# A change to a kernel

A Trainium2 kernel in raw Bass. Each change is traced through the code before it is run; then its result is given, and at the end why.

## The inputs

From the reference program:

~~~python
D_MODEL = 1024
BATCH = 1
SEQ = 512
DEPTH = 2
DEC_BATCH = 1
DEC_SEQ = 64
PAST_LEN = 512
CHUNK = 64
N_MIXERS = 2
N_SSD_LAYERS = (DEPTH + 1) // 2
N_CMLP_LAYERS = DEPTH // 2
SSD_D_INNER = 2 * D_MODEL
SSD_HEAD_DIM = 64
SSD_HEADS = SSD_D_INNER // SSD_HEAD_DIM
SSD_GROUPS = 8
SSD_STATE = 128
SSD_CONV = 4
SSD_CONV_DIM = SSD_D_INNER + 2 * SSD_GROUPS * SSD_STATE
SSD_IN_DIM = SSD_D_INNER + SSD_CONV_DIM + SSD_HEADS
CM_BLOCK = 128
CM_WIDTH = 2 * D_MODEL
CM_GROUPS = 8
FFN_HIDDEN = 4 * D_MODEL
DN_ALPHA = (2 * DEPTH) ** 0.25
DN_BETA = (8 * DEPTH) ** -0.25
LN_EPS = 1e-5
kernel_name = "hybrid_ssd_chunk_gmlp_streaming_step"
_drawn_inputs = setup_inputs
def setup_inputs(seed: int = 0) -> dict:
    key = jax.random.key(seed)
    ks = jax.random.split(key, 32)
    f32 = jnp.float32
    def nrm(k, shape, scale):
        return jax.random.normal(k, shape, f32) * scale
    nS, nC = N_SSD_LAYERS, N_CMLP_LAYERS
    dt0 = jnp.exp(jax.random.uniform(ks[8], (nS, SSD_HEADS), f32, np.log(1e-3), np.log(1e-1)))
    dt_bias = dt0 + jnp.log(-jnp.expm1(-dt0))
    return {
        "x_prompt": nrm(ks[0], (BATCH, SEQ, D_MODEL), 1.0),
        "x_sample": nrm(ks[1], (DEC_BATCH, DEC_SEQ, D_MODEL), 1.0),
        "state_ssm": nrm(ks[2], (nS, DEC_BATCH, SSD_HEADS, SSD_HEAD_DIM, SSD_STATE), 0.5),
        "state_conv": nrm(ks[3], (nS, DEC_BATCH, SSD_CONV - 1, SSD_CONV_DIM), 1.0),
        "ssd_w_in": nrm(ks[4], (nS, D_MODEL, SSD_IN_DIM), D_MODEL ** -0.5),
        "ssd_conv_w": nrm(ks[5], (nS, SSD_CONV, SSD_CONV_DIM), SSD_CONV ** -0.5),
        "ssd_conv_b": nrm(ks[6], (nS, SSD_CONV_DIM), 0.02),
        "ssd_dt_bias": dt_bias,
        "ssd_a_log": jnp.log(jax.random.uniform(ks[9], (nS, SSD_HEADS), f32, 1.0, 16.0)),
        "ssd_d": 1.0 + nrm(ks[10], (nS, SSD_HEADS), 0.1),
        "ssd_norm_w": 1.0 + nrm(ks[11], (nS, SSD_D_INNER), 0.02),
        "ssd_w_out": nrm(ks[12], (nS, SSD_D_INNER, D_MODEL), SSD_D_INNER ** -0.5 * DN_BETA),
        "cm_w_in": nrm(ks[13], (nC, D_MODEL, 2 * CM_WIDTH), D_MODEL ** -0.5),
        "cm_b_in": nrm(ks[14], (nC, 2 * CM_WIDTH), 0.02),
        "cm_ln_g": 1.0 + nrm(ks[15], (nC, CM_WIDTH), 0.02),
        "cm_ln_b": nrm(ks[16], (nC, CM_WIDTH), 0.02),
        "cm_w_s": nrm(ks[17], (nC, CM_GROUPS, CM_BLOCK, CM_BLOCK), CM_BLOCK ** -0.5),
        "cm_b_s": 1.0 + nrm(ks[18], (nC, CM_GROUPS, CM_BLOCK), 0.1),
        "cm_w_out": nrm(ks[19], (nC, CM_WIDTH, D_MODEL), CM_WIDTH ** -0.5 * DN_BETA),
        "ffn_w1": nrm(ks[20], (DEPTH, D_MODEL, FFN_HIDDEN), D_MODEL ** -0.5),
        "ffn_w2": nrm(ks[21], (DEPTH, FFN_HIDDEN, D_MODEL), FFN_HIDDEN ** -0.5 * DN_BETA),
        "ln1_g": 1.0 + nrm(ks[22], (DEPTH, D_MODEL), 0.02),
        "ln1_b": nrm(ks[23], (DEPTH, D_MODEL), 0.02),
        "ln2_g": 1.0 + nrm(ks[24], (DEPTH, D_MODEL), 0.02),
        "ln2_b": nrm(ks[25], (DEPTH, D_MODEL), 0.02),
    }
def setup_inputs(seed=0):
    import zlib
    import numpy as np
    out = dict(_drawn_inputs(seed))
    spreads = {}
    factors = {'ssd_norm_w': 7.215, 'cm_ln_g': 2.752, 'cm_ln_b': 2.901}
    for name, (base, spread) in spreads.items():
        noise = np.random.default_rng([zlib.crc32(name.encode()), seed]).standard_normal(out[name].shape)
        drawn = base * np.exp(spread * noise) if base else spread * noise
        out[name] = __import__('jax').numpy.asarray(drawn.astype(out[name].dtype))
    for name, factor in factors.items():
        out[name] = (out[name] * factor).astype(out[name].dtype)
    return out
~~~

## The kernel

This version passes the check below. Parts that the changes do not touch are left out, as marked.

~~~python
from contextlib import ExitStack
from functools import partial
import concourse.bass as bass
from concourse import mybir
F32 = mybir.dt.float32
F32R = mybir.dt.float32r
ALU = mybir.AluOpType
ACT = mybir.ActivationFunctionType
P = 128
D = 1024
KT = D // P
TP, TS = 512, 64
# ... lines 13 to 20 left out
GROUPS, HPG, HD, NST = 8, 4, 64, 128
# ... lines 22 to 27 left out
NTOK = 5
V_BANK = [2, 4, 5, 6, 7]
V2_AT = 16 * T - 4 * NTOK * P
# ... lines 31 to 34 left out
EARLY = 2
U_E = U_FFN0 + 64
U_V = U_E + EARLY
U_U = U_V + 16
U_CMOUT = U_U + 16 - EARLY
# ... lines 40 to 42 left out
PV_GRP = PV_CONV + GROUPS * 20
PV_BU = PV_GRP + GROUPS * 4
PV_LN = PV_BU + 16
PV_DTB = PV_LN + 4 * 16
PV_ALOG = PV_DTB + 1
PV_CMG = PV_ALOG + 1
PV_CMB = PV_CMG + 16
# ... lines 50 to 57 left out
def slot_turn(u):
    return (u if u < U_V else u - 16) // 2
def gate_unit(k):
    return U_E + k if k < EARLY else U_U + k - EARLY
FFN_BLOCKS = [("up", 0), ("up", 1), ("down", 0), ("up", 2), ("down", 1), ("up", 3), ("down", 2), ("down", 3)]
class Semaphores:
    def __init__(self, sem):
# ... lines 65 to 117 left out
        self.h_ready = sem("h_ready")
        self.gate_ready = sem("gate_ready")
        self.sq_ready = sem("sq_ready")
        self.sq_sum = sem("sq_sum")
        self.ms_done = sem("ms_done")
        self.ms_ln = sem("ms_ln")
        self.rms_ready = sem("rms_ready")
        self.yn_f = sem("yn_f")
        self.yn_hi = sem("yn_hi")
        self.yn_lo = sem("yn_lo")
        self.ctail_ready = sem("ctail_ready")
        self.tail_out = sem("tail_out")
        self.hid_ready = sem("hid_ready")
        self.hid_hi = sem("hid_hi")
        self.hid_lo = sem("hid_lo")
        self.res_ready = sem("res_ready")
        self.stat_zero = sem("stat_zero")
        self.sum1_ready = sem("sum1_ready")
        self.sqr_ready = sem("sqr_ready")
        self.sqr_b_ready = sem("sqr_b_ready")
        self.sum2_ready = sem("sum2_ready")
        self.half_done = sem("half_done")
        self.res_half = sem("res_half")
        self.ext_hi = sem("ext_hi")
        self.ext_lo = sem("ext_lo")
        self.xt_hi = sem("xt_hi")
        self.xt_lo = sem("xt_lo")
        self.d_sums = sem("d_sums")
        self.d_msq = sem("d_msq")
        self.d_mean = sem("d_mean")
        self.d_var = sem("d_var")
        self.d_ln = sem("d_ln")
        self.d_rstd = sem("d_rstd")
        self.d_mr = sem("d_mr")
        self.gain_ready = sem("gain_ready")
        self.cd_ready = sem("cd_ready")
        self.t_ready = sem("t_ready")
        self.rl_ready = sem("rl_ready")
        self.rn_scaled = sem("rn_scaled")
# ... lines 157 to 162 stand in the diff
        self.xn_centred = sem("xn_centred")
        self.xn_hi = sem("xn_hi")
        self.xn_f = sem("xn_f")
        self.xn_lo = sem("xn_lo")
        self.y_out = sem("y_out")
        self.end_half = sem("end_half")
        self.end_res0 = sem("end_res0")
        self.end_res1 = sem("end_res1")
        self.end_sq = sem("end_sq")
        self.end_sum = sem("end_sum")
        self.end_sum_sq = sem("end_sum_sq")
        self.end_stat = sem("end_stat")
        self.end_msq = sem("end_msq")
        self.end_mean = sem("end_mean")
        self.end_var = sem("end_var")
        self.end_ln = sem("end_ln")
        self.end_rstd = sem("end_rstd")
        self.end_mr = sem("end_mr")
        self.end_mr_ps = sem("end_mr_ps")
        self.end_scaled = sem("end_scaled")
        self.end_centred = sem("end_centred")
        self.end_centred_pool = sem("end_centred_pool")
        self.end_affine = sem("end_affine")
        self.bb_in = sem("bb_in")
        self.ws_in = sem("ws_in")
        self.bs_in = sem("bs_in")
        self.ws_masked = sem("ws_masked")
        self.v_done = sem("v_done")
        self.v_bias = sem("v_bias")
        self.v_gelu = sem("v_gelu")
        self.v_stat = sem("v_stat")
        self.v_mv = sem("v_mv")
        self.v_ln = sem("v_ln")
        self.v_rs = sem("v_rs")
        self.v_zero = sem("v_zero")
        self.wsum_done = sem("wsum_done")
        self.wsum_ready = sem("wsum_ready")
        self.vm_ready = sem("vm_ready")
        self.sbias_ready = sem("sbias_ready")
# ... lines 202 to 209 left out
class Memory:
    def __init__(self, nc, ctx):
# ... lines 212 to 214 left out
        def put(name, shape, dt=F32, offset=None):
# ... lines 216 to 218 left out
            where = self.at if offset is None else (offset + 31) // 32 * 32
            assert where + n <= end, (name, where + n - end)
            if offset is None:
                self.at += (n + 31) // 32 * 32
            return nc.alloc_sbuf_tensor_at(name, shape, dt, offset=where)
        self.xh_ext = put("xh", [P, KT, TX], F32R)
        self.xl_ext = put("xl", [P, KT, TX], F32R)
# ... lines 226 to 235 left out
        self.pv = put("pv", [P, PV_N])
# ... lines 237 to 275 left out
        self.xr = put("xr", [P, KT, T], offset=t0)
        self.dtt = put("dtt", [P, 8, DTW], offset=y0)
        row = T * 4
        self.r = put("r", [P, KT, T], offset=t0)
# ... lines 280 to 288 left out
        self.ta = put("ta", [P, 2, T], offset=t0 + 22 * row)
        self.mean = put("mean", [P, 2, HT], offset=t0 + 24 * row)
        self.again = put("again", [P, 2, 2 * KT], offset=t0 + 25 * row)
        self.cd = put("cd", [P, 2, 2], offset=t0 + 25 * row + 128)
        self.dbias = put("dbias", [P, EARLY], offset=t0 + 25 * row + 160)
        self.v1 = put("v1", [P, 8, NTOK, P], offset=t0)
# ... lines 295 to 303 left out
        self.vm = put("vm", [P, 2, NTOK, P], offset=g0)
        g0 += 2 * NTOK * P * 4
# ... lines 306 to 313 left out
        self.vst = put("vst", [P, NTOK, 4, 6], offset=g0)
        g0 += NTOK * 4 * 6 * 4
        self.vmv = put("vmv", [P, NTOK, 2], offset=g0)
        g0 += 64
        self.vrs = put("vrs", [P, NTOK, 1], offset=g0)
        self.ps = ctx.enter_context(nc.psum_tensor("ps", [P, 8, 512], F32))
        self.acum_dram = nc.dram_tensor("acum_scratch", [HEADS, T], F32).ap()
        self.sem = S = Semaphores(lambda name: ctx.enter_context(nc.semaphore(name)))
        self.w_in = [S.w_in0, S.w_in1, S.w_in2, S.w_in3]
        self.slot_evac = [S.slot_evac0, S.slot_evac1]
# ... lines 324 to 348 left out
def pv_pair(m, n):
    at = PV_LN + 16 * n
    return m.pv[:, at:at + KT], m.pv[:, at + KT:at + 2 * KT]
def gain_bias_columns(m, n):
    at = PV_LN + 16 * n
    return m.pv[:, at:at + 2 * KT].rearrange("p (j k) -> p k j", j=2)
def gain_and_bias(m, n, k):
    at = PV_LN + 16 * n + k
    return m.pv[:, at:at + 1], m.pv[:, at + 8:at + 9]
# ... lines 358 to 361 left out
def halves(ap):
    return ap.rearrange("p (h t) -> p h t", h=2)
# ... lines 364 to 369 left out
def sync_program(sp, m, A):
    S = m.sem
# ... lines 372 to 386 left out
    for h in range(2):
        for k in range(0, KT, 2):
# ... lines 389 to 397 left out
def pool_program(pool, m, A):
    S = m.sem
    def split(u, s, arrived):
        pool.wait_ge(m.w_in[s], arrived)
        pool.tensor_tensor(m.tick[:, 1:2], m.tick[:, 0:1], m.tick[:, 0:1], ALU.add)
        pool.tensor_scalar(m.wh[:, s], m.wraw[:, s], 1.0, 1.0, ALU.mult, ALU.mult).then_inc(S.w_hi, 1)
        pool.wait_ge(S.w_hi, u + 1)
        pool.tensor_tensor(m.wl[:, s], m.wraw[:, s], m.wh[:, s], ALU.subtract).then_inc(S.w_ready, 1)
    def split_one(u):
        split(u, u % RING, 16 * (u // RING + 1))
    def run(u0, n):
        with pool.Fori(0, n) as i:
            for j in range(RING):
                u = u0 + j
                split(4 * i + u, u % RING, 16 * i + 16 * (u // RING + 1))
    def square_b6(n, u0):
        u = u0 + 6
        pool.wait_ge(m.slot_evac[u % 2], slot_turn(u) + 1)
        pool.wait_ge(S.sum2_ready, 10 * n + 5)
        r = half_of(m.r, 6, 1)
        pool.tensor_tensor(half_of(m.sqm, 0, 1), r, r, ALU.mult).then_inc(S.sqr_b_ready, 1)
    def norm(n, u0):
        split_one(u0)
        split_one(u0 + 1)
        square_b6(n, u0 - 8)
        split_one(u0 + 2)
        split_one(u0 + 3)
    pool.memset(m.tick[:, :], 0.0).then_inc(S.tick_zero, 1)
    pool.wait_ge(S.tick_zero, 1)
    pool.memset(m.ident[:, :], 0.0).then_inc(S.consts, 1)
    pool.memset(m.causal[:, :], 1.0).then_inc(S.consts, 1)
    pool.memset(m.ones[:, :], 1.0).then_inc(S.consts, 1)
    pool.memset(m.eps[:, :], EPS).then_inc(S.consts, 1)
    pool.memset(m.tokd[:, NCH - 1, :], 0.0).then_inc(S.tokd_zero, 1)
    pool.wait_ge(S.consts, 2)
    pool.affine_select(out=m.ident[:, :], in_=m.ident[:, :], compare_op=ALU.not_equal, fill=1.0, base=0,
                       pattern=[[-1, P]], channel_multiplier=1).then_inc(S.consts, 1)
    pool.affine_select(out=m.causal[:, :], in_=m.causal[:, :], compare_op=ALU.is_ge, fill=0.0, base=0,
                       pattern=[[1, P]], channel_multiplier=-1).then_inc(S.consts, 1)
    pool.wait_ge(S.w_ready, 2)
    for u in range(2, 5):
        split_one(u)
    run(5, (U_FFN0 - 5) // RING)
# ... lines 441 to 446 stand in the diff
                       pattern=[[0, 8], [1, BLK]], channel_multiplier=-1).then_inc(S.ws_masked, 1)
    run(U_E + 8, (U_FFN1 - U_E) // RING - 2)
    norm(2, U_FFN1)
    run(U_FFN1 + 4, (UNITS - U_FFN1) // RING - 1)
    for h in range(2):
        pool.wait_ge(S.end_mr, h + 1)
        for k in range(1, KT, 2):
            pool.wait_ge(S.end_scaled, 4 * h + k // 2 + 1)
            pool.tensor_tensor(m.na[:, k % 4], m.na[:, k % 4], m.mr[:, h], ALU.subtract).then_inc(S.end_centred_pool, 1)
def tensor_program(pe, m, A):
    S = m.sem
    mm = pe.matmul
    def products(out, w, k, x, start, stop):
        w_hi, w_lo = m.wh[:, w, k * P:(k + 1) * P], m.wl[:, w, k * P:(k + 1) * P]
        mm(out, w_hi, x[0], start=start, stop=False)
        mm(out, w_hi, x[1], start=False, stop=False)
        return mm(out, w_lo, x[0], start=False, stop=stop)
    def unit(u, w, turn, xh, xl, half=half_of):
        s = w % 2
        pe.wait_ge(S.w_ready, u + 1)
        wait(pe, m.slot_evac[s], turn)
        for h, k in [(h, k) for h in range(2) for k in range(KT)]:
            x = half(xh, k, h), half(xl, k, h)
            last = products(m.ps[:, 2 * s + h, 0:x[0].shape[-1]], w, k, x, k == 0, k == KT - 1)
        last.then_inc(S.gemm_done, 1)
    def run_few(u0, n, xh, xl, half=half_of):
        for u in range(u0, u0 + n):
            unit(u, u % RING, slot_turn(u), xh, xl, half=half)
    def run(u0, n, xh, xl, half=half_of):
        with pe.Fori(0, n) as i:
            for j in range(RING):
                unit(4 * i + (u0 + j), (u0 + j) % RING, 2 * i + slot_turn(u0 + j), xh, xl, half=half)
    def deferred_sums(n):
        for h in range(2):
            pe.wait_ge(S.sum1_ready, 10 * n + 8 + 2 * h)
            mm(m.ps[:, 4 + h, 0:HT], m.ones[:, :], m.s1[:, h], start=True, stop=True)
            pe.wait_ge(S.sum2_ready, 10 * n + 8 + 2 * h)
            last = mm(m.ps[:, 6 + h, 0:HT], m.ones[:, :], m.s2[:, h], start=True, stop=True)
        last.then_inc(S.d_sums, 1)
    def last_block(n, u0, xh, xl):
        run_few(u0, 6, xh, xl)
        for h in range(2):
            for u in (u0 + 6, u0 + 7):
                s = u % 2
                if h == 0:
                    pe.wait_ge(S.w_ready, u + 1)
                    pe.wait_ge(m.slot_evac[s], slot_turn(u))
                for k in range(KT):
                    last = products(m.ps[:, 2 * s + h, 0:HT], u % RING, k, (half_of(xh, k, h), half_of(xl, k, h)),
                                    k == 0, k == KT - 1)
# ... lines 497 to 512 left out
    def end_block(u0, xh, xl):
        run_few(u0, 4, xh, xl)
        for h in range(2):
            for u in range(u0 + 4, u0 + 8):
# ... lines 517 to 521 left out
                elif h == 0:
                    pe.wait_ge(m.slot_evac[s], slot_turn(u))
                if (h, u) == (1, u0 + 5):
                    end_sums_first()
                for k in range(KT):
                    last = products(m.ps[:, 2 * s + h, 0:HT], u % RING, k, (half_of(xh, k, h), half_of(xl, k, h)),
                                    k == 0, k == KT - 1)
                last.then_inc(S.gemm_done if h else S.end_half, 1)
        end_sums_second()
    def first_unit(n, u):
        s = u % 2
        for h in range(2):
            pe.wait_ge(S.xt_lo, 10 * n + 8 + 2 * h)
            if h == 0:
                pe.wait_ge(S.w_ready, u + 1)
                pe.wait_ge(m.slot_evac[s], slot_turn(u))
# ... lines 538 to 540 left out
            for k in range(KT):
                x = ext_half(m.xh_ext, k, h), ext_half(m.xl_ext, k, h)
                last = products(m.ps[:, 2 * s + h, 0:x[0].shape[-1]], u % RING, k, x, k == 0, k == KT - 1)
        last.then_inc(S.gemm_done, 1)
    def first_units():
        for step in range(KT + 4):
            for u, k in ((1, step - 4), (0, step)):
                if not 0 <= k < KT:
# ... lines 549 to 551 left out
                if u == 0:
                    if k == 0:
                        pe.wait_ge(S.w_first, 1)
                    if k == KT // 2:
                        pe.wait_ge(S.w_ready, 1)
                    pe.wait_ge(S.x_lo, k + 1)
                for h in range(2):
                    last = products(m.ps[:, 2 * u + h, 0:HT], u, k, (half_of(m.xh, k, h), half_of(m.xl, k, h)),
                                    k == 0, k == KT - 1)
                if k == KT - 1:
# ... lines 562 to 614 left out
    def group(g, even, first=False, last=False):
        def nxt(j):
            if last:
                run_few(U_WOUT + j, 1, m.hh[:, 0:8], m.hl[:, 0:8])
            else:
                u0 = U_SSD + 6 + j
                unit(6 * g + u0, (u0 + (0 if even else 6)) % RING, 3 * g + slot_turn(u0), m.xh, m.xl)
# ... lines 622 to 635 left out
        nxt(3)
        chunk_out(g, 4)
        nxt(4)
        if last:
            mean_squares(g)
        nxt(5)
    group(0, True, first=True)
    for g in range(1, GROUPS - 1):
        group(g, g % 2 == 0)
    pe.wait_ge(S.yn_lo, GROUPS // 2)
    group(GROUPS - 1, False, last=True)
    run_few(U_WOUT + 6, 2, m.hh[:, 0:8], m.hl[:, 0:8])
    pe.wait_ge(S.yn_lo, GROUPS)
    last_block(0, U_WOUT + 8, m.hh[:, 8:16], m.hl[:, 8:16])
    def ffn(layer, u0):
        n = 2 * layer
        first_unit(n, u0)
        run_few(u0 + 1, 3, m.xh_ext, m.xl_ext, ext_half)
        run(u0 + 4, 3, m.xh_ext, m.xl_ext, ext_half)
        for b, (kind, c) in enumerate(FFN_BLOCKS):
            k = 8 * (c % 2)
            if kind == "down":
                pe.wait_ge(S.hid_lo, 32 * layer + 8 * (c + 1))
                if c == 3:
                    (end_block if layer else partial(last_block, 1))(u0 + 8 * b, m.hh[:, k:k + 8], m.hl[:, k:k + 8])
                else:
                    run(u0 + 8 * b, 2, m.hh[:, k:k + 8], m.hl[:, k:k + 8])
            elif b > 1:
                run(u0 + 8 * b, 2, m.xh_ext, m.xl_ext, ext_half)
    ffn(0, U_FFN0)
    first_unit(1, U_E)
    run_few(U_E + 1, EARLY - 1, m.xh_ext, m.xl_ext, ext_half)
    def v_products(t, kp, kk):
        n = TS if t == 4 else P
        s, k = (U_V + kp) % RING, 2 * kp + kk
        out = m.ps[0:n, V_BANK[t], :]
        x_hi, x_lo = m.hh[:, k, t * P:t * P + n], m.hl[:, k, t * P:t * P + n]
        w_hi, w_lo = m.wh[:, s, kk * 512:kk * 512 + 512], m.wl[:, s, kk * 512:kk * 512 + 512]
        mm(out, x_hi, w_hi, start=(k == 0), stop=False)
# ... lines 675 to 687 stand in the diff
                elif t < 4 and k == KT - 1:
                    last.then_inc(S.v_done, 1)
    def v_block(b):
        for kp in range(4):
            pe.wait_ge(S.w_ready, 4 * b + (U_V + kp + 1))
            for t in range(NTOK):
                if kp == 0:
                    pe.wait_ge(S.v_gelu, 5 * b + (t - 4))
                for kk in range(2):
                    last = v_products(t, kp, kk)
                if kp == 3 and t < 4:
                    last.then_inc(S.v_done, 1)
            last.then_inc(S.gemm_done, 1)
    v_first()
    with pe.Fori(1, 4) as b:
        v_block(b)
    def spatial(k, j, ws):
        pe.wait_ge(S.vm_ready, k + 1)
        for t in range(4):
            mm(m.ps[:, 4 + 2 * j, t * BLK:(t + 1) * BLK], m.vm[:, j, t, :], ws, start=True, stop=True)
        mm(m.ps[:, 5 + 2 * j, 0:TS], m.vm[0:TS, j, 4, :], ws[0:TS, 0:TS], start=True, stop=True)
        mm(m.ps[:, 5 + 2 * j, TS:2 * TS], m.vm[0:TS, j, 4, :], m.ident[0:TS, 0:TS],
           start=True, stop=True).then_inc(S.mix_done, 1)
    pe.wait_ge(S.v_gelu, 5 * 3 + 1)
    run_few(gate_unit(2), 1, m.hh, m.hl)
    pe.wait_ge(S.v_gelu, 5 * 3 + 5)
    pe.wait_ge(S.ws_masked, 1)
    for b in range(2):
        last = mm(m.ps[:, 6 + b, :].rearrange("p (g t) -> p g t", t=BLK), m.ones[:, :], m.wst[:, 4 * b:4 * b + 4, :],
                  start=True, stop=True)
    last.then_inc(S.wsum_done, 1)
    for k in range(16):
        if 1 < k < 15:
            run_few(gate_unit(k + 1), 1, m.hh, m.hl)
        elif k == 15:
            pe.wait_ge(S.uv_lo, 8)
            run_few(U_CMOUT, 1, m.xh, m.xl)
        if k == 1:
            pe.wait_ge(S.wsum_ready, 1)
# ... lines 727 to 731 left out
def scalar_program(act, m, A):
    S = m.sem
    f = act.activation
    act.dma_start(m.xr[:, 0:2], A["x"][:, 0:2]).then_inc(m.x_in[0], 16)
    act.dma_start(m.pv[:, :], A["pv"]).then_inc(S.pv_in, 16)
# ... lines 737 to 748 left out
    for k in range(4, KT):
        x_round(k)
    act.wait_ge(S.pv_in, 16)
    f(m.nega[:, :], m.pv[:, PV_ALOG:PV_ALOG + 1], ACT.Exp).then_inc(S.dt_act, 1)
    act.wait_ge(m.slot_evac[0], 1)
# ... lines 754 to 758 left out
    def raw_tile(g, j, u):
# ... lines 760 to 768 left out
        f(r[:, 2 * HALO + TP:RAW], m.ps[:, 2 * s + 1, TP - HT:HT], ACT.Copy).then_inc(m.slot_evac[s], 1)
    def silu_z(g, j, u):
# ... lines 771 to 773 left out
        f(halves(m.zs[:, j]), bank_pair(m, s), ACT.Silu).then_inc(m.slot_evac[s], 1)
# ... lines 775 to 804 left out
    def rms(g):
        act.wait_ge(S.ms_done, g + 1)
        wait(act, S.yn_f, 2 * g)
        f(halves(m.rms[:, :]), m.ps[:, 6:8, 0:HT], ACT.Ln, bias=m.eps[:, :], scale=1.0 / (HPG * HD)).then_inc(S.ms_ln, 1)
# ... lines 809 to 814 left out
    act.wait_ge(S.x_lo, KT)
# ... lines 816 to 870 left out
    act.wait_ge(S.ctail_ready, 2 * 4 * GROUPS)
    act.dma_start(A["conv_tail"], m.ctail[:, :, :, :, :]).then_inc(S.tail_out, 16)
    def square(n, idx):
        wait(act, S.sum2_ready, 10 * n + (idx - 1))
        j = idx % 2
        out, src = (m.sqm[:, j], m.r[:, idx]) if idx < 6 else \
            (half_of(m.sqm, j, 0), half_of(m.r, idx, 0))
        f(out, src, ACT.Square).then_inc(S.sqr_ready, 1)
    def layer_norm_deferred(n, u0):
        gain, bias = pv_pair(m, n)
        if n == 1:
            act.wait_ge(S.rn_ready, 8)
        else:
            act.wait_ge(S.res_ready, 8 * (n // 2 + 1))
        f(m.xh_ext[:, :, T:TX], gain_bias_columns(m, n), ACT.Copy).then_inc(S.ext_hi, 1)
        def round_scaled(k, h=None):
            cut = (lambda t: t[:, k]) if h is None else (lambda t: half_of(t, k, h))
            f(cut(m.xh), cut(m.r), ACT.Identity, scale=gain[:, k:k + 1]).then_inc(S.xt_hi, 1)
        for k in range(6):
            act.wait_ge(m.slot_evac[(u0 + k) % 2], slot_turn(u0 + k) + 1)
            square(n, k)
            round_scaled(k)
        for j in range(2):
            act.wait_ge(S.res_half, 2 * n + j + 1)
            square(n, 6 + j)
            round_scaled(6 + j, 0)
        for j in range(2):
            act.wait_ge(m.slot_evac[(u0 + 6 + j) % 2], slot_turn(u0 + 6 + j) + 1)
            round_scaled(6 + j, 1)
        f(half_of(m.sqm, 1, 1), half_of(m.r, 7, 1), ACT.Square).then_inc(S.sqr_ready, 1)
        f(m.table_load[:, :], m.eps[:, :], ACT.Ln)
        act.wait_ge(S.d_sums, n + 1)
        f(m.msq[:, :, :], m.ps[:, 4:6, 0:HT], ACT.Square, scale=1.0 / D).then_inc(S.d_msq, 1)
        f(m.mean[:, :, :], m.ps[:, 4:6, 0:HT], ACT.Copy, scale=1.0 / D).then_inc(S.d_mean, 1)
        act.wait_ge(S.d_var, 2 * n + 2)
        f(m.msq[:, :, :], m.msq[:, :, :], ACT.Ln, bias=m.eps[:, :]).then_inc(S.d_ln, 1)
        act.wait_ge(S.d_ln, n + 1)
        f(m.rstd[:, :, :], m.msq[:, :, :], ACT.Exp, scale=-0.5).then_inc(S.d_rstd, 1)
    def early_bias(k):
# ... lines 910 to 918 stand in the diff
        gain, bias = gain_and_bias(m, 1, k)
        act.wait_ge(S.xn_centred, k + 1)
        f(m.hh[:, k], m.r[:, k], ACT.Identity, bias=bias, scale=gain).then_inc(S.xn_hi, 1)
        f(m.r[:, k], m.r[:, k], ACT.Identity, bias=bias, scale=gain).then_inc(S.xn_f, 1)
    def end_norm(u0):
        act.wait_ge(S.stat_zero, 8)
        for k in range(4):
            act.wait_ge(m.slot_evac[(u0 + k) % 2], slot_turn(u0 + k) + 1)
            wait(act, S.end_sum_sq, k - 1)
            f(m.sqm[:, k % 2], m.r[:, k], ACT.Square).then_inc(S.end_sq, 1)
        def square_half(idx):
            r, sq = end_half_tile(m, idx)
            act.wait_ge(S.end_res1 if idx >= 8 else S.end_res0, idx % 4 + 1)
            act.wait_ge(S.end_sum_sq, idx - 1)
            f(sq, r, ACT.Square).then_inc(S.end_sq, 1)
        def mean_squared(h):
            act.wait_ge(S.end_stat, h + 1)
            f(m.msq[:, h], m.ps[:, 4 + h, 0:HT], ACT.Square, scale=1.0 / D).then_inc(S.end_msq, 1)
            f(m.mean[:, h], m.ps[:, 4 + h, 0:HT], ACT.Copy, scale=1.0 / D).then_inc(S.end_mean, 1)
        def deviation(h):
            act.wait_ge(S.end_var, 2 * h + 2)
            f(m.msq[:, h], m.msq[:, h], ACT.Ln, bias=m.eps[:, :]).then_inc(S.end_ln, 1)
            act.wait_ge(S.end_ln, h + 1)
            f(end_rstd(m, h), m.msq[:, h], ACT.Exp, scale=-0.5).then_inc(S.end_rstd, 1)
        def scaled_mean(h):
            act.wait_ge(S.end_mr, h + 1)
            f(end_scaled_mean(m, h), m.mr[:, h], ACT.Copy).then_inc(S.end_mr_ps, 1)
        def affine(h, pair):
            for k in (2 * pair, 2 * pair + 1):
                if k % 2:
                    act.wait_ge(S.end_centred_pool, 4 * h + pair + 1)
                else:
                    act.wait_ge(S.end_centred, 4 * h + pair + 1)
                gain, bias = gain_and_bias(m, 3, k)
                f(half_of(m.r, k, h), m.na[:, k % 4], ACT.Identity, bias=bias, scale=gain).then_inc(S.end_affine, 1)
        f(m.table_load[:, :], m.eps[:, :], ACT.Ln)
        for idx in range(4, 9):
            square_half(idx)
        mean_squared(0)
        deviation(0)
        square_half(9)
        scaled_mean(0)
        affine(0, 0)
        square_half(10)
        f(m.table_load[:, :], m.eps[:, :], ACT.Ln)
        affine(0, 1)
        square_half(11)
        affine(0, 2)
        mean_squared(1)
        deviation(1)
        affine(0, 3)
        scaled_mean(1)
        for pair in range(4):
            affine(1, pair)
    def ffn(layer, u0):
        for b, (kind, c) in enumerate(FFN_BLOCKS):
            if kind == "up":
                with act.Fori(0, 4) as i:
                    for j in range(2):
                        u = u0 + 8 * b + j
                        before = 32 * layer + 8 * c + j
                        act.wait_ge(S.gemm_done, 2 * i + (u + 1))
                        f(m.cd[:, j], m.ps[:, 2 * (u % 2) + 1, HT:HT + 2], ACT.Copy).then_inc(S.cd_ready, 1)
                        act.wait_ge(S.t_ready, 2 * i + (before + 1))
                        f(m.rl[:, j], m.ta[:, j], ACT.Relu, bias=m.cd[:, j, 1:2], scale=-1.0).then_inc(S.rl_ready, 1)
                        act.wait_ge(S.rl_ready, 2 * i + (before + 1))
                        if before >= 2:
                            act.wait_ge(S.hid_lo, 2 * i + (before - 1))
                        f(m.hq[:, j], m.rl[:, j], ACT.Square).then_inc(S.hid_ready, 1)
                        f(one(m.hh, 2 * i + (8 * (c % 2) + j)), m.rl[:, j], ACT.Square).then_inc(S.hid_hi, 1)
                        if c < 2 and j == 1:
                            k = i + 4 * c
                            act.wait_ge(S.gain_ready, layer + 1)
                            act.wait_ge(S.rn_centred, i + (8 * layer + 4 * c + 1))
                            f(one(m.r, k), one(m.r, k), ACT.Identity, bias=m.again[:, layer, bass.ds(i + (KT + 4 * c), 1)],
                              scale=m.again[:, layer, bass.ds(k, 1)]).then_inc(S.rn_ready, 1)
    act.wait_ge(S.tail_out, 16)
    layer_norm_deferred(0, U_WOUT + 8)
    ffn(0, U_FFN0)
# ... lines 998 to 1011 stand in the diff
                  ).then_inc(S.bs_in, 16)
    act.wait_ge(S.v_zero, 4)
    for part, place in ((0, "v1"), (1, "v2")):
        with act.Fori(0, 2) as i:
            for t in range(NTOK):
                n = TS if t == 4 else P
                act.wait_ge(S.v_bias, 5 * i + (10 * part + t + 1))
                if part == 0:
                    dst = m.v1[0:n, bass.ds(4 * i, 4), t, :]
                else:
                    dst = m.v2[0:n, bass.ds(i, 1), V2_AT:].rearrange(
                        "p a (m t c) -> p (a m) t c", t=NTOK, c=P)[:, :, t, :]
                f(dst, m.ps[0:n, V_BANK[t], :].rearrange("p (m c) -> p m c", c=P), ACT.Gelu_apprx_tanh).then_inc(S.v_gelu, 1)
    act.wait_ge(S.v_mv, NTOK)
    f(m.vrs[:, :, :], m.vmv[:, :, 1:2], ACT.Ln, bias=m.eps[:, :]).then_inc(S.v_ln, 1)
    act.wait_ge(S.v_ln, 1)
    f(m.vrs[:, :, :], m.vrs[:, :, :], ACT.Exp, scale=-0.5).then_inc(S.v_rs, 1)
    def u_gelu(k):
        u = gate_unit(k)
        act.wait_ge(S.gemm_done, u + 1)
        wait(act, S.uv_ready, k - 3)
        f(halves(m.ug[:, k % 4]), bank_pair(m, u % 2), ACT.Gelu_apprx_tanh, bias=m.pv[:, PV_BU + k:PV_BU + k + 1]
          ).then_inc(m.slot_evac[u % 2], 1)
    def uv_round(k):
        act.wait_ge(S.uv_ready, k + 1)
        f((m.xh if k < 8 else m.hh)[:, k], m.sb[:, k % 2], ACT.Copy).then_inc(S.uv_hi, 1)
        act.wait_ge(S.vrow_ready, k + 1)
        act.dma_start(A["v_rows"][:, k], m.vrow[:, k % 2]).then_inc(m.vrow_out[k % 2], 16)
    u_gelu(2)
    act.wait_ge(S.wsum_done, 1)
    f(m.wsb[:, :, :].rearrange("p (b g) t -> p b (g t)", b=2), m.ps[:, 6:8, :], ACT.Copy).then_inc(S.wsum_ready, 1)
    for k in range(16):
        if 0 < k < 14:
            u_gelu(k + 2)
        uv_round(k)
    layer_norm_deferred(2, U_CMOUT + 8)
    ffn(1, U_FFN1)
    end_norm(UNITS - 8)
def vector_program(dve, m, A):
    S = m.sem
# ... lines 1052 to 1064 left out
    for k in range(4, KT):
        x_low(k)
    dve.wait_ge(S.x_lo, KT)
# ... lines 1068 to 1073 left out
    for c, (h, at, to, n) in ((0, (0, 0, 0, Q)), (1, (0, Q, 0, Q)), (2, (0, 2 * Q, 0, HT - 2 * Q)),
                              (2, (1, 0, HT - 2 * Q, 3 * Q - HT)), (3, (1, 3 * Q - HT, 0, Q))):
        rows = slice(32 * c, 32 * c + 32)
        ts(d[rows, 0, to:to + n], m.ps[rows, h, at:at + n], m.pv[rows, PV_DTB:PV_DTB + 1], None, ALU.add)
    ts(d[:, 0, Q:DTW], m.ps[:, 1, TP - HT:HT], m.pv[:, PV_DTB:PV_DTB + 1], None, ALU.add).then_inc(m.slot_evac[0], 1)
# ... lines 1079 to 1099 left out
    def conv_params(g):
        a = 20 * g + PV_CONV
        src = m.pv[:, a:a + 20] if isinstance(g, int) else m.pv[:, bass.ds(a, 20)]
        wait(dve, S.conv_tap, 16 * g)
        cp(m.cpar[:, :, :].rearrange("p a b -> p (a b)"), src).then_inc(S.cpar_ready, 1)
    def conv(g, j):
# ... lines 1106 to 1108 left out
        turn = slot_turn(u)
        dve.wait_ge(m.slot_evac[s], 3 * g + (turn + 1))
# ... lines 1111 to 1137 left out
    def skip_params(g):
        a = 4 * g + PV_GRP
        wait(dve, S.y_skip, 5 * g)
        cp(m.skip[:, :], m.pv[:, a:a + 2] if isinstance(g, int) else m.pv[:, bass.ds(a, 2)]).then_inc(S.skip_ready, 1)
    def norm_params(g):
        a = 4 * g + (PV_GRP + 2)
        wait(dve, S.yn_f, 2 * g)
        cp(m.normw[:, :], m.pv[:, a:a + 2] if isinstance(g, int) else m.pv[:, bass.ds(a, 2)]).then_inc(S.normw_ready, 1)
# ... lines 1146 to 1227 left out
    def gate(g):
        for j in range(2):
            s = (U_SSD + 4 + j) % 2
            dve.wait_ge(m.slot_evac[s], 3 * g + (slot_turn(U_SSD + 4 + j) + 1))
# ... lines 1232 to 1246 left out
    def residual_first(u0, i, j, k=None, x=(m.xh, m.xl)):
        u = u0 + j
        s = u % 2
        k = 2 * i + j if k is None else k
        dve.wait_ge(S.gemm_done, 2 * i + (u + 1))
        stt(halves(one(m.r, k)), halves(one(x[0], k).bitcast(F32)), ALPHA, bank_pair(m, s),
            ALU.mult, ALU.add).then_inc(m.slot_evac[s], 1)
        dve.wait_ge(m.slot_evac[s], i + (slot_turn(u) + 1))
# ... lines 1255 to 1305 left out
    def residual_add(u0, i, j, k=None):
        u = u0 + j
        s = u % 2
        r = halves(one(m.r, 2 * i + j if k is None else k))
        dve.wait_ge(S.gemm_done, 2 * i + (u + 1))
        dve.wait_ge(m.slot_evac[1 - s], i + (slot_turn(u - 1) + 1))
        tt(r, bank_pair(m, s), r, ALU.add).then_inc(m.slot_evac[s], 1)
# ... lines 1313 to 1331 left out
    def scaled_lo(n, turn, k, h=None):
        cut = (lambda t: t[:, k]) if h is None else (lambda t: half_of(t, k, h))
# ... lines 1334 to 1336 left out
    def layer_norm(n, u0):
        if n == 1:
            dve.wait_ge(S.rn_ready, 8)
        else:
# ... lines 1341 to 1344 left out
            ts(m.again[:, n // 2], m.pv[:, at:at + 2 * KT], ALPHA, None, ALU.mult).then_inc(S.gain_ready, 1)
            dve.wait_ge(S.res_ready, 8 * (n // 2 + 1))
        dve.wait_ge(S.ext_hi, n + 1)
        tt(m.xl_ext[:, :, T:TX], gain_bias_columns(m, n), m.xh_ext[:, :, T:TX], ALU.subtract).then_inc(S.ext_lo, 1)
        dve.memset(m.s1[:, :, :], 0.0).then_inc(S.stat_zero, 1)
        dve.memset(m.s2[:, :, :], 0.0).then_inc(S.stat_zero, 1)
        dve.wait_ge(S.stat_zero, 2 * n + 2)
        for k in range(6):
            u = u0 + k
            residual_add(u, 0, 0, k)
            dve.wait_ge(m.slot_evac[u % 2], slot_turn(u) + 1)
            sums(n, k, k % 2, m.s1[:, :, :], m.s2[:, :, :], halves(m.r[:, k]), halves(m.sqm[:, k % 2]))
            scaled_lo(n, k + 1, k)
        def add_a(j):
            s = (u0 + 6 + j) % 2
            r = half_of(m.r, 6 + j, 0)
            dve.wait_ge(S.half_done, 2 * n + j + 1)
            tt(r, m.ps[:, 2 * s, 0:HT], r, ALU.add).then_inc(S.res_half, 1)
            dve.wait_ge(S.res_half, 2 * n + j + 1)
            sums(n, 6 + j, j, m.s1[:, 0], m.s2[:, 0], r, half_of(m.sqm, j, 0))
        def add_b(j):
            u = u0 + 6 + j
            r = half_of(m.r, 6 + j, 1)
            dve.wait_ge(S.gemm_done, u + 1)
            tt(r, m.ps[:, 2 * (u % 2) + 1, 0:HT], r, ALU.add).then_inc(m.slot_evac[u % 2], 1)
        def sums_b(j):
            u = u0 + 6 + j
            dve.wait_ge(m.slot_evac[u % 2], slot_turn(u) + 1)
            sums(n, 8 + j, j, m.s1[:, 1], m.s2[:, 1], half_of(m.r, 6 + j, 1), half_of(m.sqm, j, 1))
        add_a(0)
        scaled_lo(n, 7, 6, 0)
        add_a(1)
        scaled_lo(n, 8, 7, 0)
        add_b(0)
        sums_b(0)
        scaled_lo(n, 9, 6, 1)
        add_b(1)
        scaled_lo(n, 10, 7, 1)
        sums_b(1)
        dve.wait_ge(S.d_msq, n + 1)
        stt(m.msq[:, :, :], m.ps[:, 6:8, 0:HT], 1.0 / D, m.msq[:, :, :], ALU.mult, ALU.subtract).then_inc(S.d_var, 1)
        dve.wait_ge(S.d_var, 2 * n + 1)
        ts(m.msq[:, :, :], m.msq[:, :, :], 0.0, None, ALU.max).then_inc(S.d_var, 1)
# ... lines 1388 to 1400 stand in the diff
        r = halves(m.r[:, k])
        tt(r, r, m.rstd[:, :, :], ALU.mult).then_inc(S.xn_scaled, 1)
        dve.wait_ge(S.d_mr, 2)
        dve.wait_ge(S.xn_scaled, k + 1)
        tt(r, r, m.mr[:, :, :], ALU.subtract).then_inc(S.xn_centred, 1)
    def normed_lo(k):
        dve.wait_ge(S.xn_hi, k + 1)
        dve.wait_ge(S.xn_f, k + 1)
        tt(m.hl[:, k], m.r[:, k], m.hh[:, k], ALU.subtract).then_inc(S.xn_lo, 1)
    def end_norm(u0):
        dve.wait_ge(S.rn_ready, 16)
        dve.memset(m.s1[:, :, :], 0.0).then_inc(S.stat_zero, 1)
        dve.memset(m.s2[:, :, :], 0.0).then_inc(S.stat_zero, 1)
        dve.wait_ge(S.stat_zero, 8)
        def end_sum(idx, s1, s2, tile, sq):
            wait(dve, S.end_sum, idx)
            tt(s1, s1, tile, ALU.add).then_inc(S.end_sum, 1)
            dve.wait_ge(S.end_sq, idx + 1)
            wait(dve, S.end_sum_sq, idx)
            tt(s2, s2, sq, ALU.add).then_inc(S.end_sum_sq, 1)
        for k in range(4):
            u = u0 + k
            residual_add(u, 0, 0, k)
            dve.wait_ge(m.slot_evac[u % 2], slot_turn(u) + 1)
            end_sum(k, m.s1[:, :, :], m.s2[:, :, :], halves(m.r[:, k]), halves(m.sqm[:, k % 2]))
        def add(h, j):
            u = u0 + 4 + j
            if h == 0:
                dve.wait_ge(S.end_half, j + 1)
            else:
                dve.wait_ge(S.gemm_done, u + 1)
            res = S.end_res1 if h else S.end_res0
            r, sq = end_half_tile(m, 4 + 4 * h + j)
            tt(r, m.ps[:, 2 * (u % 2) + h, 0:HT], r, ALU.add).then_inc(res, 1)
            if (h, j) != (1, 3):
                dve.wait_ge(res, j + 1)
                end_sum(4 + 4 * h + j, m.s1[:, h], m.s2[:, h], r, sq)
        def variance(h):
            dve.wait_ge(S.end_msq, h + 1)
# ... lines 1440 to 1470 left out
    def normalized(layer, u, c, i, j):
        ta = m.ta[:, j]
# ... lines 1473 to 1475 left out
            dve.wait_ge(S.rl_ready, 2 * i + (done - 1))
        stt(halves(ta), m.mean[:, :, :], m.cd[:, j, 0:1], bank_pair(m, u % 2), ALU.mult, ALU.subtract
            ).then_inc(m.slot_evac[u % 2], 1)
        dve.wait_ge(m.slot_evac[u % 2], i + (slot_turn(u) + 1))
        tt(halves(ta), halves(ta), m.rstd[:, :, :], ALU.mult).then_inc(S.t_ready, 1)
    def residual_tile(layer, c, i):
        r = halves(one(m.r, i + 4 * c))
        turn = 8 * layer + 4 * c + 1
        tt(r, r, m.rstd[:, :, :], ALU.mult).then_inc(S.rn_scaled, 1)
        dve.wait_ge(S.d_mr, 2 * layer + 1)
        dve.wait_ge(S.rn_scaled, i + turn)
        tt(r, r, m.mr[:, :, :], ALU.subtract).then_inc(S.rn_centred, 1)
    def hidden_lo(layer, c, i, j):
        done = 32 * layer + 8 * c + j
        dve.wait_ge(S.hid_hi, 2 * i + (done + 1))
        dve.wait_ge(S.hid_ready, 2 * i + (done + 1))
        k = 2 * i + (8 * (c % 2) + j)
        tt(one(m.hl, k), m.hq[:, j], one(m.hh, k), ALU.subtract).then_inc(S.hid_lo, 1)
    def up_pair(layer, u, c, i):
        normalized(layer, u, c, i, 0)
        if not isinstance(i, int):
            hidden_lo(layer, c, i - 1, 1)
        normalized(layer, u + 1, c, i, 1)
        if c < 2:
            residual_tile(layer, c, i)
        hidden_lo(layer, c, i, 0)
    def ffn(layer, u0):
        for b, (kind, c) in enumerate(FFN_BLOCKS):
            if kind == "up":
                up_pair(layer, u0 + 8 * b, c, 0)
                with dve.Fori(1, 4) as i:
                    up_pair(layer, u0 + 8 * b, c, i)
                hidden_lo(layer, c, 3, 1)
            elif c == 3:
                end_norm(u0 + 8 * b) if layer else layer_norm(1, u0 + 8 * b)
            else:
                block(u0 + 8 * b, "add", 2 * layer + 1)
    residual_first(U_WOUT + 6, 0, 0, 6)
    residual_first(U_WOUT + 6, 0, 1, 7)
# ... lines 1515 to 1528 stand in the diff
    dve.wait_ge(S.gemm_done, U_V)
    v2 = m.v2[TS:P, :, V2_AT:].rearrange("p a (m t c) -> p a m t c", t=NTOK, c=P)
    for a in range(2):
        dve.memset(v2[:, a, :, 4, :], 0.0).then_inc(S.v_zero, 1)
    dve.memset(m.vmv[:, :, :], 0.0).then_inc(S.v_zero, 1)
    dve.wait_ge(S.bb_in, 16)
    def v_bias(b, t):
        n = TS if t == 4 else P
        if t < 4:
            dve.wait_ge(S.v_done, 4 * b + (t + 1))
        else:
            dve.wait_ge(S.gemm_done, 4 * b + (U_V + 4))
        bank = m.ps[0:n, V_BANK[t], :]
        row = m.bb[0:n, bass.ds(512 * b, 512)] if not isinstance(b, int) else m.bb[0:n, 512 * b:512 * (b + 1)]
        tt(bank, bank, row, ALU.add).then_inc(S.v_bias, 1)
    for part in range(2):
        with dve.Fori(0, 2) as i:
            for t in range(NTOK):
                v_bias(i + 2 * part, t)
                if t > 0:
                    v_stats(dve, m, part, i, t - 1)
            v_stats(dve, m, part, i, NTOK - 1)
    dve.wait_ge(S.v_stat, 20)
    dve.wait_ge(S.v_zero, 4)
    for t in range(NTOK):
        n = TS if t == 4 else P
        dve.bn_aggr(m.vmv[0:n, t, :], m.vst[0:n, t, :, :].rearrange("p a b -> p (a b)")).then_inc(S.v_mv, 1)
    dve.wait_ge(S.v_rs, 1)
    dve.wait_ge(S.v_mv, NTOK)
    v2_tiles = [m.v2[:, a, V2_AT:].rearrange("p (m t c) -> p m t c", t=NTOK, c=P) for a in range(2)]
    def norm_v(k):
        j = k % 2
        v, kv = (m.v1, k) if k < 8 else (v2_tiles[(k - 8) // 4], k % 4)
        for t in range(NTOK):
            o = ts(m.vm[:, j, t, :], v[:, kv, t, :], m.vmv[:, t, 0:1], m.vrs[:, t, 0:1], ALU.subtract, ALU.mult)
        o.then_inc(S.vm_ready, 1)
    def spatial_bias(k):
        stt(m.sbias[:, k % 2], m.wsb[:, k // 2], m.pv[:, PV_CMB + k:PV_CMB + k + 1], m.bsb[:, k // 2], ALU.mult, ALU.add
            ).then_inc(S.sbias_ready, 1)
    def mix(k):
        j, u = k % 2, gate_unit(k)
        gain, bias = m.pv[:, PV_CMG + k:PV_CMG + k + 1], m.pv[:, PV_CMB + k:PV_CMB + k + 1]
# ... lines 1571 to 1578 left out
        ts(m.vrow[:, j], m.ps[:, 5 + 2 * j, TS:2 * TS], gain, bias, ALU.mult, ALU.add).then_inc(S.vrow_ready, 1)
        dve.wait_ge(S.s_bias, 2 * k + 2)
        if k < EARLY:
            dve.wait_ge(S.early_gelu, k + 1)
        else:
            dve.wait_ge(m.slot_evac[u % 2], slot_turn(u) + 1)
# ... lines 1585 to 1606 left out
def v_stats(dve, m, part, i, t):
    S = m.sem
# ... lines 1609 to 1612 left out
    else:
        src = m.v2[0:n, bass.ds(i, 1), V2_AT:].rearrange(
            "p a (m t c) -> p (a m) t c", t=NTOK, c=P)[:, :, t, :]
# ... lines 1616 to 1637 left out
def stream_units(w):
    k, n = w.shape
    return w.reshape(k // UNIT, KT, P, n // P, P).transpose(0, 3, 2, 1, 4).reshape(-1, P, UNIT)
def tiles(v):
    return v.reshape(v.shape[:-1] + (-1, P)).transpose((len(v.shape),) + tuple(range(len(v.shape))))
def kernel(x_prompt, x_sample, state_ssm, state_conv, ssd_w_in, ssd_conv_w, ssd_conv_b, ssd_dt_bias, ssd_a_log, ssd_d,
# ... lines 1644 to 1664 left out
    parts.append(gate[:EARLY])
    parts.append(v.reshape(4, 2, P, 4, 512).transpose(3, 0, 2, 1, 4).reshape(16, P, UNIT))
    parts.append(gate[EARLY:])
# ... lines 1668 to 1677 left out
    pv = f(np.concatenate([
# ... lines 1679 to 1681 left out
    assert pv.shape == (P, PV_N)
# ... lines 1683 to 1685 left out
    arrays = {
        "wstream": wstream,
        "x": f(xt.T.reshape(KT, P, T).transpose(1, 0, 2)),
        "pv": pv,
# ... lines 1690 to 1695 left out
    outs = {
        "y": (P, KT, T), "ssm_p": (NST, HEADS * HD), "ssm_s": (NST, HEADS * HD),
# ... lines 1698 to 1714 left out
~~~

## The check

Each version is built for the chip and then run in the instruction-level simulator with its race detector on. The run must end, and the outputs must be finite and agree with the reference within bounds. A version can fail by a data race, a semaphore race, a deadlock, NaN or inf, wrong values, a read of memory that it has not written, or a refusal by the build. The simulator fills memory that was never written with NaN and refuses most reads of bytes that still belong to an earlier tile.

## Change 1, to the kernel above

~~~diff
--- before.py
+++ after.py
@@ -157,6 +157,7 @@
         self.rn_centred = sem("rn_centred")
         self.rn_ready = sem("rn_ready")
         self.early_cd = sem("early_cd")
+        self.early_db = sem("early_db")
         self.early_t = sem("early_t")
         self.early_gelu = sem("early_gelu")
         self.xn_scaled = sem("xn_scaled")
@@ -441,6 +442,7 @@
     norm(0, U_FFN0)
     run(U_FFN0 + 4, (U_E - U_FFN0) // RING - 1)
     norm(1, U_E)
+    pool.wait_ge(S.xn_lo, 3)
     run(U_E + 4, 1)
     pool.wait_ge(S.ws_in, 16)
     pool.affine_select(out=m.wst[:, :, :], in_=m.wst[:, :, :], compare_op=ALU.is_ge, fill=0.0, base=0,
@@ -675,13 +677,14 @@
         mm(out, x_hi, w_lo, start=False, stop=False)
         return mm(out, x_lo, w_hi, start=False, stop=(k == KT - 1))
     def v_first():
-        pe.wait_ge(m.slot_evac[U_E % 2], slot_turn(U_E) + 1)
         pe.wait_ge(S.d_mean, 2)
         pe.wait_ge(S.d_var, 3)
         for k in range(KT):
             pe.wait_ge(S.xn_lo, k + 1)
             pe.wait_ge(S.w_ready, U_V + k // 2 + 1)
-            for t in range(NTOK):
+            for t in (1, 2, 3, 4, 0) if k == 0 else range(NTOK):
+                if (k, t) == (0, 0):
+                    pe.wait_ge(m.slot_evac[U_E % 2], slot_turn(U_E) + 1)
                 last = v_products(t, k // 2, k % 2)
                 if t == 4 and k % 2:
                     last.then_inc(S.gemm_done, 1)
@@ -910,9 +913,9 @@
         act.wait_ge(S.gemm_done, U_E + k + 1)
         f(m.cd[:, k], m.ps[:, 2 * ((U_E + k) % 2) + 1, HT:HT + 2], ACT.Copy).then_inc(S.early_cd, 1)
     def early_gelu(k):
-        act.wait_ge(S.early_cd, 2 * k + 1)
-        f(m.dbias[:, k:k + 1], m.cd[:, k, 1:2], ACT.Identity, bias=m.pv[:, PV_BU + k:PV_BU + k + 1]).then_inc(S.early_cd, 1)
-        act.wait_ge(S.early_cd, 2 * k + 2)
+        act.wait_ge(S.early_cd, k + 1)
+        f(m.dbias[:, k:k + 1], m.cd[:, k, 1:2], ACT.Identity, bias=m.pv[:, PV_BU + k:PV_BU + k + 1]).then_inc(S.early_db, 1)
+        act.wait_ge(S.early_db, k + 1)
         act.wait_ge(S.early_t, k + 1)
         f(m.ug[:, k], m.ta[:, k], ACT.Gelu_apprx_tanh, bias=m.dbias[:, k:k + 1], scale=-1.0).then_inc(S.early_gelu, 1)
     def normed_tile(k):
@@ -998,14 +1001,15 @@
     layer_norm_deferred(1, U_E - 8)
     early_bias(0)
     normed_tile(0)
+    normed_tile(1)
+    early_bias(1)
+    for k in range(2, 6):
+        normed_tile(k)
     early_gelu(0)
-    normed_tile(1)
-    normed_tile(2)
-    early_bias(1)
-    normed_tile(3)
     early_gelu(1)
-    for k in range(4, KT):
+    for k in range(6, KT):
         normed_tile(k)
+    act.wait_ge(S.early_gelu, EARLY)
     act.dma_start(m.bb[:, :], A["bias_v"].to_broadcast([P, CMW])).then_inc(S.bb_in, 16)
     act.dma_start(m.wst[:, :, :], A["w_spatial"]).then_inc(S.ws_in, 16)
     act.dma_start(m.bsb[:, :, :], A["b_spatial"].to_broadcast([P, 8 * BLK]).rearrange("p (g t) -> p g t", g=8)
@@ -1388,13 +1392,14 @@
         dve.wait_ge(S.d_mean, n + 1)
         dve.wait_ge(S.d_rstd, n + 1)
         tt(m.mr[:, :, :], m.mean[:, :, :], m.rstd[:, :, :], ALU.mult).then_inc(S.d_mr, 1)
-    def early_gate(k, between=None):
+    def early_gate_first(k):
         s = (U_E + k) % 2
         ta = halves(m.ta[:, k])
-        dve.wait_ge(S.early_cd, 2 * k + 1)
+        dve.wait_ge(S.early_cd, k + 1)
         stt(ta, m.mean[:, :, :], m.cd[:, k, 0:1], bank_pair(m, s), ALU.mult, ALU.subtract).then_inc(m.slot_evac[s], 1)
-        if between is not None:
-            between()
+    def early_gate_second(k):
+        s = (U_E + k) % 2
+        ta = halves(m.ta[:, k])
         dve.wait_ge(m.slot_evac[s], slot_turn(U_E + k) + 1)
         tt(ta, ta, m.rstd[:, :, :], ALU.mult).then_inc(S.early_t, 1)
     def centred_tile(k):
@@ -1515,14 +1520,18 @@
     layer_norm(0, U_WOUT + 8)
     ffn(0, U_FFN0)
     centred_tile(0)
-    early_gate(0, between=lambda: normed_lo(0))
     centred_tile(1)
+    normed_lo(0)
+    early_gate_first(0)
+    normed_lo(1)
     centred_tile(2)
-    normed_lo(1)
-    early_gate(1)
+    early_gate_second(0)
+    early_gate_first(1)
     for k in range(3, KT):
         centred_tile(k)
         normed_lo(k - 1)
+        if k == 5:
+            early_gate_second(1)
     normed_lo(KT - 1)
     dve.wait_ge(S.xn_lo, KT)
     dve.memset(m.v1[TS:P, :, 4, :], 0.0).then_inc(S.v_zero, 1)
~~~

### Trace

1. The hunks in order.
   - Semaphores: adds `early_db`.
   - Pool: adds `pool.wait_ge(S.xn_lo, 3)` before `run(U_E + 4, 1)`.
   - PE `v_first`: moves the `slot_evac` wait to just before (k, t) = (0, 0), and issues t as 1, 2, 3, 4, 0 when k is 0 (banks 4, 5, 6, 7, 2).
   - ACT `early_gelu`: renumbers `early_cd` and counts the `dbias` write on `early_db`.
   - ACT main: reorders tiles, biases and gelus, and adds `act.wait_ge(S.early_gelu, EARLY)` before the DMAs into `bb`, `wst` and `bsb`.
   - DVE: splits `early_gate` into two functions.
   - DVE main: new interleaving of these with `centred_tile` and `normed_lo`.

2. Parity of `U_E`. Pool covers units 5 to `U_FFN0` - 1 in groups of four through `run(5, (U_FFN0 - 5) // RING)`, so with RING 4 `U_FFN0` is 1 mod 4, and so is `U_E = U_FFN0 + 64`. Unit `U_E` therefore has slot 1, banks 2 and 3. Unit `U_E + 1` has slot 0, banks 0 and 1. The first V bank, `V_BANK[0]` = 2, is the only V bank shared with an early unit, and it belongs to slot 1.

3. Can the pool wait close a cycle? `norm(1, U_E)` has already split units `U_E` to `U_E + 3`. `xn_lo` 3 comes from `normed_lo(2)`, in the DVE loop at k=3. That depends on ACT `normed_tile(2)` and, earlier on both queues, on `early_bias(1)`, which waits `gemm_done` for `U_E + 1`. PE runs that unit from `w_ready` `U_E + 2`, already given. In `v_first`, k=0 and 1 need `U_V + 1` = `U_E + 3`, k=2 and 3 need `U_E + 4`, both satisfied by `norm`. k=4 is the first to need `U_E + 5`, which comes after the pool wait, and the third `xn_lo` does not depend on k=4. The sync queue is partly left out, but the weights needed up to that point are four already split. No cycle.

4. Do banks 4 to 7 still have readers when PE writes them before the moved wait? Banks 4 and 5 are read by ACT into `msq` and then `mean`; the second reader gives `d_mean`, and `pe.wait_ge(S.d_mean, 2)` covers n=1. The Trainium skill's PSUM page says the ScalarE queue is strict FIFO; the earlier `msq` read is also covered by `d_msq`, which DVE awaits before the `d_var` stt. That stt reads banks 6 and 7 and makes `d_var` 3, which PE awaits. Closed without the moved wait.

5. Bank 2: `early_gate_first(0)` reads banks 2 and 3 and increments `slot_evac[1]` to `slot_turn(U_E) + 1`; the wait stands immediately before the t=0 product. ACT's `early_bias(0)` reads only bank 3, columns HT to HT+2, and the DVE stt itself waits on it through `early_cd`. While PE writes 4 to 7, DVE reads 2 and 3 or 0 and 1: different banks, so the collision that the PSUM page describes does not arise. `start=(k == 0)` still comes first in each bank, once per bank, so accumulation is unchanged by the permutation. At k=1 and later the range is normal, so the increments for `gemm_done` at t=4, k odd and for `v_done` at k=7 keep their order.

6. `early_cd` counts. The incrementers are now only `early_bias(0)` and `early_bias(1)`, giving 1 and 2. `early_gate_first(0)` waits 1, `early_gate_first(1)` waits 2; `early_gelu` waits 1 and 2. `early_db` goes to 1 after the `dbias` write for k=0 and 2 for k=1, and each gelu waits k+1 before reading `dbias`. All increments of each come from one FIFO engine. The numbers agree.

7. Run DVE and ACT together for deadlock.
   - DVE does centred 0 and 1. ACT does bias 0, tiles 0 and 1; DVE then does lo 0, first(0), lo 1, centred 2.
   - ACT does bias 1 once PE finishes `U_E + 1`, then tile 2. DVE does second(0), whose wait is met by its own first(0), and first(1) with `early_cd` 2.
   - Middle: k=3 gives centred 3 and lo 2; k=4 gives centred 4 and lo 3; k=5 gives centred 5, lo 4 and second(1), so `early_t` is 2. ACT has tiles 3, 4 and 5 by centred 4, 5 and 6.
   - ACT then does gelu 0 (`early_t` 1) and gelu 1 (`early_t` 2). DVE at k=6 does centred 6 and lo 5, at k=7 centred 7 and lo 6, the latter needing tile 6, which comes after gelu 1. Its `early_t` is already given.
   - Last: tile 7, then lo 7. Everything advances.

8. Data hazards in the split. `early_gate_second` waits on `slot_evac` before rereading `ta`, so the same-engine read after write warned of in the Trainium skill's VectorE page is covered. `normed_lo` waits both `xn_hi` and `xn_f`. `centred_tile` keeps its `xn_scaled` wait. `ta[:, 0]`, `ta[:, 1]`, `cd[:, 0]` and `cd[:, 1]` are separate halves, so first(1) before gelu 0 overwrites nothing.

9. Could the DMAs land on `ta`, `ug`, `cd` or `dbias` too early? Some placements are left out. Before, gelu 1 stood ahead of tile 4, so ACT's wait for centred 7 (reached after `normed_lo(5)`) proved it finished. Now that chain proves only tile 5. The added `early_gelu` 2 wait restores it, and through `early_t` 2 covers the DVE reads of `mean` and `rstd` by second(1). Reads of `rstd` and `mr` by `centred_tile` are covered by tile 7's `xn_centred` 8. Tiles 6 and 7 are unproved by that chain in either version, so nothing covered before is now uncovered.

10. The later memset of `v1` still follows `xn_lo` 8, and second(1) is earlier on the same queue. Later slot waits: `gate_unit(2)` needs `slot_evac[1]` at turn of `U_E` plus 1, and `gate_unit(3)` the slot 0 count from first(1); both are still incremented once. One extra semaphore is a small addition, and no operand changes its engine or memory.

11. No fault follows. The riskiest new access is PE writing banks 4 to 7 before the early unit is drained, closed by `pe.wait_ge(S.d_mean, 2)` and `pe.wait_ge(S.d_var, 3)`, with bank 2 still behind its own wait. The DMA overwrite is closed by the new `early_gelu` wait. The forecast is a pass, with some residue for the omitted placements.

Verdict before the run: it passes the check (chance of passing: 92 in 100).

### Result

The version passed the check.

## Why change 1 passed

A near version failed with a data race:

~~~text
RaceCondition: Single-core race (core 0)
WRITE(bsb_120) without proper synchronization with prior op READ(ta_106) which is Activation instruction #552, but this WRITE is only synchronized with Activation instructions through #551. The current op is SDMA packets on HWDGE queue of Activation (qActDynamicHW) engines 0,1,2,3,4,5,6,7,8,9,10,11,12,13,14,15 (#43 on engine 0).
Prior Instruction I-1258 : ACT Activation wait:S[early_t]>=2 out=[dt.float32@ug_113_set+576:[[2304, 128], [1, 576]]] in=[dt.float32@ta_106_set+576:[[1152, 128], [1, 576]], dt.float32@dbias_110_set+1:[[2, 128], [1, 1]], -1, 0] func=ActivationFunctionType.Gelu_apprx_tanh  update:S[early_gelu]++1
[cut]
~~~

From that version to this one:

~~~diff
--- before.py
+++ after.py
@@ -1004,8 +1004,11 @@
     normed_tile(1)
     early_bias(1)
-    for k in range(2, KT):
+    for k in range(2, 6):
         normed_tile(k)
     early_gelu(0)
     early_gelu(1)
+    for k in range(6, KT):
+        normed_tile(k)
+    act.wait_ge(S.early_gelu, EARLY)
     act.dma_start(m.bb[:, :], A["bias_v"].to_broadcast([P, CMW])).then_inc(S.bb_in, 16)
     act.dma_start(m.wst[:, :, :], A["w_spatial"]).then_inc(S.ws_in, 16)
@@ -1528,6 +1531,7 @@
         centred_tile(k)
         normed_lo(k - 1)
+        if k == 5:
+            early_gate_second(1)
     normed_lo(KT - 1)
-    early_gate_second(1)
     dve.wait_ge(S.xn_lo, KT)
     dve.memset(m.v1[TS:P, :, 4, :], 0.0).then_inc(S.v_zero, 1)
~~~

The place most easily broken is the ACT queue's `act.dma_start(m.bb...)`, `m.wst` and `m.bsb` after the reordered gelus. The message shows that `bsb` overlaps `ta`. `act.wait_ge(S.early_gelu, EARLY)` keeps the order: both gelus, the last ACT readers of `ta` ahead of these DMAs, have completed before any of them issues.

The near version ran both gelus after all the tiles, with no such wait. Its message names the second gelu, #552 (`wait:S[early_t]>=2`, reading `ta_106_set+576`), as unordered with the `bsb` write. Synchronization reached only #551, likely the second `dbias` write, on which ACT itself waits through `early_db`.

Moving the gelus before tiles 6 and 7 would not alone order gelu 1: `xn_centred` 8 follows `normed_lo(5)`, which proves ACT only through tile 5, and the `early_db` wait proves it only through the second `dbias` write (not run without the wait). A call of `early_gate_second(1)` ahead of `normed_lo(6)`, here at `k == 5`, is needed for that order, because gelu 1 now precedes tile 6, for which `normed_lo(6)` waits. Left at its old place, it would deadlock (not run).

The rule is in the message: issue order on ACT's queue does not order a DMA after an earlier ACT read; a completion wait does.

On a chip. No chip run of this version is shown, and a pass in the simulator leaves that open.

The trace in hindsight. The forecast was right. Step 9 decided it: it found that the old chain now proves only tile 5 and that the `early_gelu` wait restores the cover. Step 7 rightly closed the deadlock question around `early_gate_second(1)`.

One detail is false. Step 9 says "the DVE reads of `mean` and `rstd` by second(1)"; `early_gate_second` reads `ta` and `rstd`, while `mean` is read in `early_gate_first`. That read is still covered, since `early_gate_second(1)` waits on the `slot_evac` that it increments.

Steps 3 and 9 rested partly on left-out lines: the sync queue, and the placements of `bb`, `wst` and `bsb`. The pass settles both doubts for the simulator. The near message confirms the overlap of `bsb` with `ta`.

To carry over. When a reorder moves the last compute readers of a buffer closer to a DMA that overwrites its bytes from the same queue, recount which completed instruction the remaining waits prove; where that falls short of the last reader, look for a wait on its own semaphore.
